# A change to a kernel

A Trainium2 kernel in raw Bass. Each change is traced through the code before it is run; then its result is given, and at the end why.

## The inputs

From the reference program:

~~~python
D_MODEL = 1024
BATCH = 1
SEQ = 512
DEPTH = 2
DEC_BATCH = 8
DEC_SEQ = 4
PAST_LEN = 1024
PAGE_SIZE = 128
D_MIX = D_MODEL
A_WIDTH = D_MIX // 2
A_HD = 64
A_HEADS = A_WIDTH // A_HD
A_KV = 2
A_G = A_HEADS // A_KV
CMP_BLOCK = 64
TOPK = 16
WINDOW = 512
Q_BLOCK = 64
ROPE_THETA = 10000.0
FORCE = float(A_G + 1)
M_WIDTH = D_MIX - A_WIDTH
M_HEADS = 4
M_DV = M_WIDTH // M_HEADS
M_DK = M_DV // 2
M_CHUNK = 64
D_FF = ((8 * D_MODEL) // 3 + 127) // 128 * 128
CONV_W = 3
EPS = 1e-6
IN_SPLITS = (A_HEADS * A_HD, 2 * A_KV * A_HD, 2 * A_KV * A_HD, 2 * A_KV * A_HD, 3 * A_HEADS,
             M_HEADS * M_DK, M_HEADS * M_DK, M_WIDTH, M_WIDTH, 2 * M_HEADS)
IN_WIDTH = sum(IN_SPLITS)
kernel_name = 'nsa_mlstm_convffn_hybrid_step'
F32 = jnp.float32
~~~

The reference program's inputs, by name, type and shape:

~~~text
x_prompt: float32 [1, 512, 1024]
x_sample: float32 [8, 4, 1024]
cache_cmp_kv: float32 [2, 80, 128, 2, 2, 64]
cache_sel_kv: float32 [2, 80, 128, 2, 2, 64]
cache_win_kv: float32 [2, 8, 512, 2, 2, 64]
state_mlstm_C: float32 [2, 8, 4, 64, 128]
state_mlstm_n: float32 [2, 8, 4, 64]
state_mlstm_m: float32 [2, 8, 4]
state_ffn_conv: float32 [2, 8, 2, 2816]
page_table: int32 [8, 8]
c_prompt: float32 [1, 1024]
c_sample: float32 [8, 1024]
norm1_g: float32 [2, 1024]
norm2_g: float32 [2, 1024]
w_mod: float32 [2, 1024, 6144]
b_mod: float32 [2, 6144]
w_in: float32 [2, 1024, 2848]
b_if: float32 [2, 8]
mlstm_norm_g: float32 [2, 512]
w_out: float32 [2, 1024, 1024]
w_up: float32 [2, 1024, 5632]
w_conv: float32 [2, 3, 2816]
b_conv: float32 [2, 2816]
w_down: float32 [2, 2816, 1024]
final_g: float32 [1024]
~~~

## The kernel

This version passes the check below. Parts that the changes do not touch are left out, as marked.

~~~python
import numpy as np
import concourse.bass as bass
from concourse import mybir
from contextlib import ExitStack
D = 1024
SEQ = 512
DEPTH = 2
NB = 8
NT = 4
PAST = 1024
PAGE = 128
N_PHYS = 80
HD = 64
# ... lines 14 to 21 left out
FF = 2816
EPS = 1e-6
KC = D // 128
TS = NB * NT
TT = SEQ + TS
HALF = TT // 2
PT_ = SEQ // 128
NPG = PAST // PAGE
NEG = -1e30
C_Q, C_KC, C_KS, C_KW, C_G = 0, 512, 768, 1024, 1280
C_MQ, C_MK, C_MV, C_MO, C_IF = 1304, 1560, 1816, 2328, 2840
IN_W = 2848
IN_SLABS = [(512 * i, min(512, IN_W - 512 * i)) for i in range(6)]
FC = FF // 128
U = 16
UPW = 2 + SEQ + NB * (NT + 2)
# ... lines 38 to 41 left out
def shape_constants():
# ... lines 43 to 49 left out
    half = HD // 2
# ... lines 51 to 72 left out
    tb, tt = np.arange(TS) // NT, np.arange(TS) % NT
# ... lines 74 to 92 left out
    sb = np.full((128, TS), NEG, f)
# ... lines 94 to 97 left out
    it[:TS] = tb[:, None] == np.arange(NB)[None, :]
    c["inbatchT"] = it
    lt = np.zeros((128, NB), f)
    lt[:TS] = (tb[:, None] == np.arange(NB)[None, :]) & (tt[:, None] == NT - 1)
    c["lastT"] = lt
    return [np.ascontiguousarray(c[n].reshape(128, -1), dtype=f) for n in _NAMES + _SEQ_NAMES]
# ... lines 104 to 109 stand in the diff
    X = mybir.AxisListType.X
    (y_p, y_s, p_cmp, p_sel, p_win, p_C, p_n, p_m, p_conv,
     s_cmp, s_sel, s_win, s_C, s_n, s_m, s_conv) = O
    ctx = ExitStack()
# ... lines 114 to 119 stand in the diff
            K[n] = cst[:, at:at + w]
            at += w
        ident, ones = K["ident"], K["ones"]
        def view(name, pattern, **kw):
# ... lines 124 to 137 stand in the diff
        colsA = sb("colsA", [128, 64])
        colsB = sb("colsB", [128, 96])
        rows_bc = sb("rows_bc", [128, 512 + 8])
        rstd = sb("rstd", [128, TT])
        gates = sb("gates", [128, PT_, 24])
        gates_s = sb("gates_s", [TS, 24])
# ... lines 144 to 148 left out
        ps = [ctx.enter_context(nc.psum_tensor(f"ps{i}", [128, 512], F)) for i in range(8)]
        class carve:
            def __init__(self, region):
                self.r, self.at = region, 0
            def __call__(self, *shape):
                n = int(np.prod(shape))
                a = self.r[:, self.at:self.at + n]
                self.at += n
                assert self.at <= self.r.shape[1], (self.at, self.r.shape)
                if len(shape) == 1:
                    return a
                names = "abcd"[:len(shape)]
                return a.rearrange(f"p ({' '.join(names)}) -> p {' '.join(names)}",
                                   **{names[i]: shape[i] for i in range(1, len(shape))})
# ... lines 163 to 167 left out
        sq = w(2, TT)
# ... lines 169 to 206 left out
        w = carve(work)
        Qm, kwb, Es, Ws = w(NB, TS), w(NB, DK), w(TS), w(TS)
        hs, hs2, h_small = w(512), w(512), w(32)
        nd = w(DV + 1)
        kws = w(MH * DK)[0:TS, :]
# ... lines 212 to 225 stand in the diff
        class Signal:
            def __init__(self, name, per_iter, trips=1, credit=0):
                self.sem = ctx.enter_context(nc.semaphore(name))
                self.name, self.per_iter, self.trips, self.credit = name, per_iter, trips, credit
            def at(self, k, L=0, j=0):
                k = k + self.credit
                assert not isinstance(k, int) or k >= 1, self.name
                return L * (self.per_iter * self.trips) + j * self.per_iter + k
        sig = Signal
# ... lines 235 to 238 left out
        PRO_LOADS = 16 * 6
        pro_silu, pro_ct = ctx.enter_context(nc.semaphore("c_silu")), ctx.enter_context(nc.semaphore("c_transposed"))
        pro_xt = ctx.enter_context(nc.semaphore("x_transposed"))
# ... lines 242 to 260 stand in the diff
            s, m = i % NSLAB, PARTS[stage]
            return L * (16 * dmas[s]) + j * (16 * m) + 16 * (first_dma[stage, s] + m * (i // NSLAB + 1))
        mod_acc, mod_copy = sig("mod_accumulated", 3, 4), sig("mod_part_copied", 3, 4)
        rows_in = ctx.enter_context(nc.semaphore("layer_rows_loaded"))
        ROWS_PER_LAYER = 16 * 10
# ... lines 266 to 272 stand in the diff
        dp_acc, dp_copy = sig("decode_parts_accumulated", 6), sig("decode_parts_copied", 6)
        in_acc = sig("in_accumulated", N_IN)
# ... lines 275 to 281 stand in the diff
        ml_num, ml_numc = sig("mlstm_num", MH), sig("mlstm_num_copied", MH)
        ml_kw, k_scaled, roped = sig("mlstm_kw_ready", 1), sig("mlstm_k_scaled", 1), sig("roped", 1)
# ... lines 284 to 311 left out
        st_in = ctx.enter_context(nc.semaphore("decode_state_loaded"))
        ms_g, ms_E, ms_W = sig("dec_neg_g_spread", MH), sig("dec_decay_masked", MH), sig("dec_decay_exp", MH)
# ... lines 314 to 325 stand in the diff
        def _(sp):
            wmod = A["w_mod"].rearrange("l (k p) n -> l p k n", p=128)
            win = A["w_in"].rearrange("l (k p) n -> l p k n", p=128)
            wout = A["w_out"].rearrange("l (k p) n -> l p k n", p=128)
            wup = A["w_up"].rearrange("l (k p) (h n) -> l p k h n", p=128, h=2)
            wdn = A["w_down"].rearrange("l (k p) n -> l p k n", p=128)
            sp.wait_ge(load_in, PRO_LOADS)
            flat = lambda a: a.rearrange("l n p a k d -> (l n) p (a k d)")
            cmp_pool, sel_pool = flat(A["cache_cmp_kv"]), flat(A["cache_sel_kv"])
            with sp.Fori(0, DEPTH) as L:
                def pages(dst, src, b, sem):
                    for p in range(NPG):
                        pg = sp.value_load(pages_sb[0:1, NPG * b + p:NPG * b + p + 1], min_val=0, max_val=N_PHYS - 1)
                        sp.dma_start(dst[:, p, :], src[bass.ds(pg + L * N_PHYS, 1)].squeeze(0)).then_inc(sem, 16)
                def load(stage, i, copies, j=0):
                    s = i % NSLAB
                    sp.wait_ge(slab_out[s], L * uses[s] + j + (first_use[stage, s] + i // NSLAB) + 1)
                    for dst, src in copies:
                        sp.dma_start(dst, src).then_inc(slab_in[s], 16)
                def sl(i, n, wd):
                    return slab[i % NSLAB][:, 0:n * wd].rearrange("p (k n) -> p k n", k=n)
# ... lines 347 to 351 left out
                for b in range(NB):
# ... lines 353 to 358 left out
                    if b >= 2:
                        sp.wait_ge(d_cm.sem, d_cm.at(b - 1, L))
                        stand_alone(sp)
                    pages(cpg[b % 2], cmp_pool, b, cpg_in[b % 2])
                for b in (4, 5):
                    sp.wait_ge(d_cm.sem, d_cm.at(b + 3, L))
                    stand_alone(sp)
                    pages(spg[b], sel_pool, b, spg_in[b // 2])
                sp.wait_ge(mx_t.sem, mx_t.at(8, L))
                stand_alone(sp)
                for b in (6, 7):
# ... lines 370 to 380 stand in the diff
            def idn(n):
                return ident[0:n, 0:n]
            for s in range(NSLAB):
                pe.sem_inc(slab_out[s], 1)
# ... lines 385 to 389 left out
            for k in range(KC):
# ... lines 391 to 395 left out
                tr(ps[2 * (k % 3) + 1][:, 0:TS], crow2[0:TS, 128 * k:128 * k + 128], idn(TS)).then_inc(pro_xt, 1)
            def norm_sums(S, L=0, frees=None):
                for k in range(KC):
                    pe.wait_ge(S["sq"].sem, S["sq"].at(k + 1, L))
                    for b in range(2):
                        ins = mm(ps[b][:, 0:HALF], ones, sq[:, k % 2, HALF * b:HALF * b + HALF],
                                 start=k == 0, stop=k == KC - 1)
                        if frees is not None and k == 0 and b == 0:
                            ins.then_inc(slab_out[frees], 1)
                    ins.then_inc(S["used"].sem, 1)
            with pe.Fori(0, DEPTH) as L:
# ... lines 407 to 412 left out
                tr(ps[6][:, 64:160], rowsB[0:96, :], idn(96)).then_inc(rows_tr.sem, 1)
                sel9 = K["sum32"][:, 0:9]
                with pe.Fori(0, 4) as j:
                    def part(i):
                        pe.wait_ge(slab_in[i % NSLAB], slab_loads("mod", i, L, j))
                        wv = slab[i][:, :].rearrange("p (k n) -> p k n", k=8)
                        for r in range(2):
                            for q in range(4):
# ... lines 421 to 423 left out
                                if k == 0 and i == 1:
                                    ins.then_inc(slab_out[0], 1)
                        ins.then_inc(mod_acc.sem, 1)
                    def gather(i):
# ... lines 428 to 431 left out
                        if i < 2:
                            ins.then_inc(slab_out[i + 1], 1)
# ... lines 434 to 455 left out
                for i, (c0, cw) in enumerate(IN_SLABS):
                    pe.wait_ge(slab_in[i % NSLAB], slab_loads("in", i, L))
                    wv = slab[i % NSLAB][:, 0:8 * cw].rearrange("p (k n) -> p k n", k=8)
# ... lines 459 to 663 left out
                for j in range(2):
# ... lines 665 to 670 left out
                    for br in range(2):
                        for b in range(4):
# ... lines 673 to 677 left out
                            for half in range(2 - br):
                                if nkt >= 2:
                                    pe.wait_ge(d_ktc.sem, d_ktc.at(nkt - 1, L, j))
                                for i in range(4):
                                    src = kv_[:, 4 * half + i, 0:128]
# ... lines 683 to 739 left out
                for h in range(MH):
# ... lines 741 to 759 left out
                    for half in range(2):
                        if h or half:
                            pe.wait_ge(ms_Cc.sem, ms_Cc.at(2 * h + half, L))
# ... lines 763 to 773 left out
                ins.then_inc(ms_t.sem, 1)
# ... lines 775 to 777 left out
                for c in range(8):
                    i = c // 4
                    if c % 4 == 0:
                        pe.wait_ge(slab_in[i % NSLAB], slab_loads("out", i, L))
                    if c >= 4:
                        pe.wait_ge(o_add.sem, o_add.at(c - 3, L))
                    wv = slab[i][:, :].rearrange("p (k n) -> p k n", k=8)
                    for k in range(KC):
                        for b in range(2):
                            ins = mm(ps[2 * (c % 4) + b][:, 0:HALF], wv[:, k, 128 * (c % 4):128 * (c % 4) + 128],
                                     xnT[:, k, HALF * b:HALF * b + HALF], start=k == 0, stop=k == KC - 1)
                            if c == 4 and k == 0 and b == 0:
                                ins.then_inc(slab_out[0], 1)
# ... lines 791 to 797 left out
                for c in range(FC):
                    ins = tr(ps[2][:, 16 * c:16 * c + 16], csrow[0:16, 128 * c:128 * c + 128], idn(16))
                ins.then_inc(cv_t.sem, 1)
# ... lines 801 to 851 stand in the diff
            norm_sums(dict(sq=final_sq, used=final_used))
            pe.wait_ge(final_xn.sem, final_xn.at(KC))
# ... lines 854 to 861 left out
        def bc(ap, axis, n):
            a = ap.unsqueeze(axis)
            shape = list(a.shape)
# ... lines 865 to 869 left out
        def _(act):
# ... lines 871 to 874 left out
            for k in range(KC):
                act.wait_ge(pro_xt, k + 1)
                A_(xT[:, k, 0:SEQ], ps[2 * (k % 3)][:, :], ACT.Copy).then_inc(pro_copy_p, 1)
            def norm_act(S, L=0):
                for k in range(KC):
                    if k >= 2:
                        act.wait_ge(S["used"].sem, S["used"].at(k - 1, L))
                    A_(sq[:, k % 2, :], xT[:, k, :], ACT.Square).then_inc(S["sq"].sem, 1)
# ... lines 883 to 889 left out
            with act.Fori(0, DEPTH) as L:
# ... lines 891 to 893 left out
                with act.Fori(0, 4) as j:
                    for i in range(3):
                        act.wait_ge(mod_acc.sem, mod_acc.at(i + 1, L, j))
                        A_(modp[:, i, :], ps[i][:, :], ACT.Copy).then_inc(mod_copy.sem, 1)
# ... lines 898 to 905 left out
                for at, n in enumerate(IN_ORDER):
                    i, t = divmod(n, 5)
                    c0, cw = IN_SLABS[i]
                    if n % 2 == 0:
                        M = 128 if t < 4 else TS
                        dst = proj[:, t, c0:c0 + cw] if t < 4 else proj_s[:, c0:c0 + cw]
                        act.wait_ge(in_acc.sem, in_acc.at(at + 1, L))
                        A_(dst, ps[n % 8][0:M, 0:cw], ACT.Copy).then_inc(in_act.sem, 1)
                    if t == 3:
# ... lines 915 to 917 left out
                        A_(dpart[:, i % 2, 0:cw], ps[(n + 1) % 8][:, 0:cw], ACT.Copy).then_inc(dp_copy.sem, 1)
# ... lines 919 to 978 left out
                with act.Fori(0, 4) as j:
# ... lines 980 to 986 left out
                    def copy(u):
# ... lines 988 to 991 left out
                        A_(PTb[:, u % 2, 0:nk], ps[3 + u % 2][:, 0:nk], ACT.Copy).then_inc(a_tc.sem, 1)
                    A_(qs[0:64, 0, :], TH[0:64, bass.ds(j, 1), :].squeeze(1), ACT.Copy)
                    A_(qs[0:64, 1, :], TH[0:64, bass.ds(j + 4, 1), :].squeeze(1), ACT.Copy).then_inc(q_stage.sem, 1)
# ... lines 995 to 1002 left out
                for n in range(8):
                    act.wait_ge(mx_t.sem, mx_t.at(n + 1, L))
                    A_(xnT[:, n, 0:SEQ], ps[n % 4][:, :], ACT.Copy).then_inc(mx_c.sem, 1)
# ... lines 1006 to 1008 left out
                for j in range(2):
                    act.wait_ge(d_csub.sem, d_csub.at(1, L, j))
                    A_(imp[:, 0:16], ps[4][:, 0:16], ACT.Exp, bias=small[:, 0:1], accum_out=small[:, 1:2]).then_inc(d_cexp.sem, 1)
                    for n in range(8):
                        act.wait_ge(d_kt.sem, d_kt.at(n + 1, L, j))
                        A_(KT[:, n // 2 % 2, 512 * (n % 2):512 * (n % 2) + 512], ps[n % 2][:, :], ACT.Copy).then_inc(d_ktc.sem, 1)
                    act.wait_ge(d_ct.sem, d_ct.at(1, L, j))
                    A_(PTc[0:64, :], ps[3][0:64, 0:128], ACT.Copy).then_inc(d_ctc.sem, 1)
                    for br in range(2):
                        nt = (8, 4)[br]
                        if br == 1:
                            for n in range(8, 12):
                                act.wait_ge(d_kt.sem, d_kt.at(n + 1, L, j))
                                A_(KT[:, n % 2, 0:512], ps[n % 2][:, :], ACT.Copy).then_inc(d_ktc.sem, 1)
# ... lines 1023 to 1029 left out
                        A_(PTs[0:TS, 8, :], ps[3][0:TS, 128:256], ACT.Copy).then_inc(d_ptc.sem, 1)
# ... lines 1031 to 1046 left out
                stand_alone(act)
                norm_act(NRM["n2"], L)
                modulate(NRM["n2"], 24, L)
# ... lines 1050 to 1073 stand in the diff
            norm_act(dict(sq=final_sq, used=final_used, var=final_var, root=final_sqrt))
            for n in range(10):
                M = 128 if n < 8 else TS
                act.wait_ge(final_tr.sem, final_tr.at(n + 1))
                A_(ybuf[0:M, n, :], ps[4 + n % 4][0:M, :], ACT.Copy).then_inc(final_copy.sem, 1)
        @block.vector
        def _(dve):
            V = nc.vector
            tt, ts_, stt, cp, red = V.tensor_tensor, V.tensor_scalar, V.scalar_tensor_tensor, V.tensor_copy, V.tensor_reduce
            drain = dve.drain
            for s in (u_cv, u_h, y_add):
                dve.sem_inc(s.sem, s.credit)
# ... lines 1086 to 1089 left out
            for k in range(KC):
                dve.wait_ge(pro_xt, k + 1)
                cp(xT[:, k, SEQ:TT], ps[2 * (k % 3) + 1][:, 0:TS]).then_inc(pro_copy_s, 1)
            def norm_rstd(S, L=0):
                dve.wait_ge(S["used"].sem, S["used"].at(KC, L))
                ts_(rstd[:, 0:HALF], ps[0][:, 0:HALF], 1.0 / D, EPS, ALU.mult, ALU.add)
                ts_(rstd[:, HALF:TT], ps[1][:, 0:HALF], 1.0 / D, EPS, ALU.mult, ALU.add).then_inc(S["var"].sem, 1)
# ... lines 1097 to 1099 left out
            def norm_dve(S, norm, scale, shift, L):
                stt(scale_n[:, :, :], modT[:, scale:scale + KC, :], 1.0, bc(colsA[:, norm:norm + KC], 2, 9), ALU.add, ALU.mult)
                norm_rstd(S, L)
                for k in range(KC):
                    tt(xnT[:, k, :], xT[:, k, :], rstd[:, :], ALU.mult).then_inc(S["xr"].sem, 1)
# ... lines 1105 to 1109 left out
            with dve.Fori(0, DEPTH) as L:
# ... lines 1111 to 1125 left out
                for at, n in enumerate(IN_ORDER):
                    i, t = divmod(n, 5)
                    c0, cw = IN_SLABS[i]
                    if n % 2 == 1:
                        M = 128 if t < 4 else TS
                        dst = proj[:, t, c0:c0 + cw] if t < 4 else proj_s[:, c0:c0 + cw]
                        dve.wait_ge(in_acc.sem, in_acc.at(at + 1, L))
                        cp(dst, ps[n % 8][0:M, 0:cw]).then_inc(in_dve.sem, 1)
# ... lines 1134 to 1138 left out
                tt(proj_s[:, C_IF:C_IF + 8], proj_s[:, C_IF:C_IF + 8], rows_bc[0:TS, 512:520], ALU.add).then_inc(if_ready.sem, 1)
# ... lines 1140 to 1346 left out
                for j in range(2):
                    for k in range(KV):
                        src = qTs[64 * k:64 * k + 64, :, bass.ds(j * 16, 16)].rearrange("p g (b t) -> p b g t", b=4)
# ... lines 1350 to 1405 left out
                    tt(aTs[:, :, :].rearrange("p a b -> p (a b)"), aTs[:, :, :].rearrange("p a b -> p (a b)"),
                                 ps[3][:, 256:384], ALU.add).then_inc(d_add.sem, 1)
# ... lines 1408 to 1421 left out
                for h in range(MH):
# ... lines 1423 to 1428 left out
                    tt(Es[0:TS, :], ps[0][0:TS, 0:TS], K["samebatch"][0:TS, :], ALU.add).then_inc(ms_E.sem, 1)
# ... lines 1430 to 1444 left out
                    for half in range(2):
# ... lines 1446 to 1449 left out
                        dve.wait_ge(ms_C.sem, ms_C.at(2 * h + half + 1, L))
                        tt(Cn[:, r, h, :], Cn[:, r, h, :], ps[4][0:64, :].rearrange("p (b d) -> p b d", b=4), ALU.add)
                        tt(nn[:, r, h], nn[:, r, h], ps[5][0:64, 0:4], ALU.add).then_inc(ms_Cc.sem, 1)
# ... lines 1453 to 1458 left out
                ts_(h_small[0:TS, 8:12], h_small[0:TS, 4:8], 1.0 / DV, EPS, ALU.mult, ALU.add).then_inc(hs_var.sem, 1)
# ... lines 1460 to 1470 left out
                dve.wait_ge(ms_t.sem, ms_t.at(1, L))
                cp(xnT[:, 4:8, SEQ:TT], ps[0][:, 0:128].rearrange("p (c t) -> p c t", c=4))
                cp(xnT[:, 0:4, SEQ:TT], aTs[:, :, :])
                dve.drain().then_inc(stage_done, 1)
                dve.wait_ge(stage_done, stage_end(12, L))
                stand_alone(dve)
                def residual(cx, lo, hi, mod):
# ... lines 1478 to 1484 stand in the diff
                    stt(x_[:, HALF:SEQ], hi[:, 0:SEQ - HALF], gp, x_[:, HALF:SEQ], ALU.mult, ALU.add)
                    drain()
                    return tt(x_[:, SEQ:TT], x_[:, SEQ:TT], tmp, ALU.add)
                for c in range(8):
                    dve.wait_ge(o_acc.sem, o_acc.at(c + 1, L))
                    residual(c, ps[2 * (c % 4)], ps[2 * (c % 4) + 1], 16 + c).then_inc(o_add.sem, 1)
# ... lines 1491 to 1494 left out
                norm_dve(NRM["n2"], 8, 32, 24, L)
                dve.wait_ge(cv_t.sem, cv_t.at(1, L))
                cp(convS[:, :, :].rearrange("p c n -> p (c n)"), ps[2][:, 0:16 * FC])
                V.memset(up[:, :, 0:2], 0.0)
# ... lines 1499 to 1506 stand in the diff
                    cp(up[:, s, 2 + SEQ:UPW].rearrange("p (b t) -> p b t", b=NB)[:, :, 0:2],
                       hist.rearrange("p (b t) -> p b t", b=NB))
                    for w_ in range(3):
# ... lines 1510 to 1516 stand in the diff
                    stt(cv[:, s, 0:n], up[:, s, 1:1 + n], cwt[:, 3 * s + 1:3 * s + 2], cv[:, s, 0:n], ALU.mult, ALU.add)
                    ul = uLast[:, cix, :] if one else uLast[:, cix, :].squeeze(1)
                    cp(ul[:, 0:2], up[:, s, SEQ:SEQ + 2])
# ... lines 1520 to 1553 stand in the diff
            norm_rstd(dict(used=final_used, var=final_var, root=final_sqrt))
            for k in range(KC):
                stt(xnT[:, k, :], xT[:, k, :], colsB[:, 88 + k:89 + k], rstd[:, :], ALU.mult, ALU.mult).then_inc(final_xn.sem, 1)
        @block.gpsimd
        def _(pool):
            ld = pool.dma_start
            pool.dma_start(cst[:, :], A["shape_constants"][:, 0:sum(_WIDTHS)]).then_inc(load_in, 16)
# ... lines 1561 to 1568 left out
            with pool.Fori(0, DEPTH) as L:
                def put(dst, src):
                    n_st[0] += 16
                    return pool.dma_start(dst, src).then_inc(stored, 16)
# ... lines 1573 to 1579 left out
                row = lambda name: A[name][L, :]
                for dst, src in ((rowsA[0:8, :], r8(row("norm1_g"))), (rowsA[8:16, :], r8(row("norm2_g"))),
# ... lines 1582 to 1588 left out
                    pool.dma_start(dst, src, allow_slow_non_contiguous=True).then_inc(rows_in, 16)
# ... lines 1590 to 1595 left out
                pool.wait_ge(ml_rows.sem, ml_rows.at(1, L))
# ... lines 1597 to 1671 left out
            for n in range(10):
                t, hf = n // 2, n % 2
                pool.wait_ge(final_copy.sem, final_copy.at(n + 1))
                dst = y_p[0, 128 * t:128 * t + 128, 512 * hf:512 * hf + 512] if t < 4 else \
# ... lines 1676 to 1704 left out
~~~

## The check

Each version is built for the chip and then run in the instruction-level simulator with its race detector on. The run must end, and the outputs must be finite and agree with the reference within bounds. A version can fail by a data race, a semaphore race, a deadlock, NaN or inf, wrong values, a read of memory that it has not written, or a refusal by the build. The simulator fills memory that was never written with NaN and refuses most reads of bytes that still belong to an earlier tile. The race detector takes semaphore waits and drains, with what follows from them, as order. Queue order serves between TensorE's matmuls and transposes, except in the row-tile case below; on another engine it does not order a compute instruction's write after an earlier compute instruction's read, whatever the distance. It also counts as data races, when nothing orders them, two engines on one PSUM bank and 32-partition quadrant, reads included; two matmuls from different row tiles of one tiling mode into one bank and quadrant; and two Pool instructions in which different Q7 cores both read or both write the same 16 partitions, the cores being counted from each operand's start partition. A wait on an engine's compute instruction covers its earlier compute instructions. Most reads of SBUF or PSUM bytes last written under another tensor's name are refused, padding included.

## Change 1, to the kernel above

~~~diff
--- before.py
+++ after.py
@@ -104,6 +104,7 @@
 _WIDTHS = [a.shape[1] for a in shape_constants()][:len(_NAMES)]
 def trunk_program(nc, A, O):
     F = mybir.dt.float32
+    FR = mybir.dt.float32r
     I32 = mybir.dt.int32
     ACT = mybir.ActivationFunctionType
     ALU = mybir.AluOpType
@@ -114,6 +115,14 @@
     with ctx:
         def sb(name, shape, dt=F):
             return ctx.enter_context(nc.sbuf_tensor(name, shape, dt))
+        rounded = {}
+        def sb_both(name, shape):
+            t = sb(name, shape)
+            n = 4 * int(np.prod(shape[1:]))
+            rounded[name] = nc.alloc_sbuf_tensor_at(name + "_r", shape, FR, offset=nc.sbuf_base - n)
+            return t
+        def fr(a):
+            return bass.AP(tensor=rounded[a.tensor.name], offset=a.offset, ap=a.ap)
         cst = sb("shape_constants", [128, sum(_WIDTHS)])
         at, K = 0, {}
         for n, w in zip(_NAMES, _WIDTHS):
@@ -124,14 +133,14 @@
             return K[name].rearrange(pattern, **kw)
         cos, sin = view("cos", "p (t d) -> p t d", t=5), view("sin", "p (t d) -> p t d", t=5)
         xT = sb("xT", [128, KC, TT])
-        xnT = sb("xnT", [128, KC, TT])
+        xnT = sb_both("xnT", [128, KC, TT])
         NSLAB = 3
-        slab = [sb(f"slab{i}", [128, 4096]) for i in range(NSLAB)]
-        big = sb("big", [128, 12288])
+        slab = [sb_both(f"slab{i}", [128, 4096]) for i in range(NSLAB)]
+        big = sb_both("big", [128, 12288])
         proj = big[:, 0:PT_ * IN_W].rearrange("p (t n) -> p t n", t=PT_)
-        hT = big[:, 0:FC * TT].rearrange("p (c n) -> p c n", c=FC)
-        proj_s = sb("proj_s", [TS, IN_W])
-        work = sb("work", [128, 10496])
+        side = sb_both("side", [128, IN_W])
+        proj_s = side[0:TS, :]
+        work = sb_both("work", [128, 10496])
         cT = sb("cT", [128, KC, 32])
         modT = sb("modT", [128, 48, 9])
         scale_n = sb("scale_n", [128, KC, 9])
@@ -212,14 +221,22 @@
         awl = w(NB, MH)
         gq = sb("gq", [128, 2, 3])
         gq_now = sb("gq_now", [128, 3])
+        w = carve(big)
+        hiU = w(2, 8, 2, 128)
+        hiD = w(4, D)
+        hid = w(4, TT)
+        convS = w(FC, 16)
+        uLast = w(FC, 18)
+        cv = w(2, UPW)
+        w = carve(side)
+        hiH = w(4, TT)
         w = carve(work)
         w.at = 2 * TT
-        convS = w(FC, 16)
-        uLast = w(FC, 18)
-        up, cv = w(2, UPW), w(2, UPW)
-        cwt, cbias = w(6), w(2)
+        up = w(2, UPW)
+        cwt, cbias, tail_g = w(6), w(2), w(TS)
+        hiX = w(KC, TT)
         ulrow = w(FF)
-        csrow = w(FF)
+        csrow = ulrow
         passed = ctx.enter_context(nc.semaphore("register_waits_passed"))
         def stand_alone(eng):
             eng.sem_inc(passed, 1)
@@ -242,19 +259,18 @@
         pro_copy_p, pro_copy_s = ctx.enter_context(nc.semaphore("x_copied_prompt")), ctx.enter_context(nc.semaphore("x_copied_decode"))
         load_in = ctx.enter_context(nc.semaphore("prologue_loaded"))
         final_sq, final_used = sig("final_squared", KC), sig("final_square_summed", KC)
-        final_sum, final_var, final_sqrt, final_rstd = (sig("final_sum", 1), sig("final_var", 1),
-                                                        sig("final_sqrt", 1), sig("final_rstd", 1))
+        final_var, final_sqrt = sig("final_var", 1), sig("final_sqrt", 1)
         final_tr, final_copy, final_xn = sig("final_transposed", 10), sig("final_copied", 10), sig("final_scaled", KC)
         stored = ctx.enter_context(nc.semaphore("outputs_stored"))
-        STAGES = [("mod", 12), ("in", 6), ("pages", 3), ("out", 2), ("up", 11), ("down", 8)]
-        PARTS = {"mod": 1, "in": 1, "pages": 0, "out": 1, "up": 2, "down": 1}
+        STAGES = [("mod", (4, 4, 4)), ("in", (2, 2, 2)), ("pages", (1, 1, 1)), ("out", (1, 1, 0)), ("ffn", (5, 6, 6))]
+        PARTS = {"mod": 1, "in": 1, "pages": 0, "out": 1, "ffn": 2}
         uses, dmas = [0] * NSLAB, [0] * NSLAB
         first_use, first_dma = {}, {}
         for name, n in STAGES:
             for s in range(NSLAB):
                 first_use[name, s], first_dma[name, s] = uses[s], dmas[s]
-                uses[s] += len(range(s, n, NSLAB))
-                dmas[s] += PARTS[name] * len(range(s, n, NSLAB))
+                uses[s] += n[s]
+                dmas[s] += PARTS[name] * n[s]
         slab_in = [ctx.enter_context(nc.semaphore(f"slab{s}_loaded")) for s in range(NSLAB)]
         slab_out = [ctx.enter_context(nc.semaphore(f"slab{s}_used")) for s in range(NSLAB)]
         def slab_loads(stage, i, L, j=0):
@@ -266,7 +282,7 @@
         rows_tr = sig("rows_transposed", 1)
         NRM = {}
         for nm in ("n1", "n2"):
-            NRM[nm] = dict(sq=sig(nm + "_squared", KC), used=sig(nm + "_square_summed", KC), sum=sig(nm + "_sum", 1),
+            NRM[nm] = dict(sq=sig(nm + "_squared", KC), used=sig(nm + "_square_summed", KC),
                            var=sig(nm + "_var", 1), root=sig(nm + "_sqrt", 1), xr=sig(nm + "_scaled", KC))
         N_IN = 6 * 5
         IN_ORDER = [n for i in range(6) for n in ([5 * i, 5 * i - 1] if i else [0]) + [5 * i + t for t in (1, 2, 3)]] + [N_IN - 1]
@@ -275,7 +291,7 @@
         in_act, in_dve = sig("in_copied_act", N_IN // 2), sig("in_copied_dve", N_IN // 2)
         if_ready, if_tr = sig("if_gates_ready", 1), sig("if_gates_transposed", 1)
         ml_abs, ml_ln = sig("forget_abs", 1), sig("forget_ln", 1)
-        ml_rows, ml_exp, ml_colt, ml_col = sig("mlstm_rows_ready", 1), sig("mlstm_rows_exp", 1), sig("mlstm_cols_transposed", 1), sig("mlstm_cols_ready", 1)
+        ml_rows, ml_exp, ml_colt = sig("mlstm_rows_ready", 1), sig("mlstm_rows_exp", 1), sig("mlstm_cols_transposed", 1)
         mt_tr, mt_cp = sig("mlstm_heads_transposed", 9), sig("mlstm_heads_copied", 9)
         ml_g, ml_qk = sig("neg_g_spread", MH), sig("mlstm_qk", MH * 4)
         ml_diag, ml_E, ml_W = sig("mlstm_diag_masked", MH), sig("mlstm_decay_ready", MH * 4), sig("mlstm_w_ready", MH * 4)
@@ -314,12 +330,16 @@
         ms_Wd, ms_num, ms_numc = sig("dec_w_ready", MH), sig("dec_num", MH), sig("dec_num_copied", MH)
         ms_C, ms_Cc = sig("dec_state", MH * 2), sig("dec_state_copied", MH * 2)
         ms_dec = sig("dec_decay_spread", 1)
-        ms_t, ms_tc = sig("dec_mix_transposed", 1), sig("dec_mix_copied", 1)
+        ms_t = sig("dec_mix_transposed", 1)
         o_acc, o_add = sig("out_accumulated", 8), sig("out_added", 8)
         cv_in, cv_t = ctx.enter_context(nc.semaphore("conv_history_loaded")), sig("history_transposed", 1)
-        u_acc, u_cp, u_cv, u_si, u_h = (sig("up_accumulated", 22), sig("u_copied", 22), sig("conv_done", 22, credit=2),
-                                        sig("silu_done", 22), sig("hidden_done", 22, credit=2))
-        y_acc, y_add = sig("down_accumulated", 8), sig("down_added", 8, credit=3)
+        NG = 5
+        u_acc, g_acc, u_cp = sig("u_accumulated", FC), sig("gate_accumulated", FC), sig("u_copied", FC)
+        u_cv, u_si, u_h = sig("conv_done", FC, credit=2), sig("silu_done", FC), sig("hidden_done", FC, credit=1)
+        w_hi, w_lo, h_hi, h_lo = sig("up_w_high", FC), sig("up_w_low", FC), sig("hidden_high", FC), sig("hidden_low", FC)
+        x_hi, x_lo = sig("x_high", KC), sig("x_low", KC)
+        d_hi, d_lo = sig("down_w_high", 2 * (NG + 1)), sig("down_w_low", 2 * (NG + 1))
+        y_acc, y_add = sig("down_accumulated", 8 * (NG + 1)), sig("down_added", 8 * (NG + 1), credit=2)
         ul_t, ul_c = sig("tail_transposed", FC), sig("tail_copied", FC)
         block = ctx.enter_context(nc.Block())
         @block.sync
@@ -370,11 +390,19 @@
                     pages(spg[b], sel_pool, b, spg_in[b // 2])
                 for i in range(2):
                     load("out", i, [(sl(i, 8, 512), wout[L, :, :, 512 * i:512 * i + 512])])
-                for i in range(11):
-                    dst = slab[i % NSLAB][:, :].rearrange("p (k h n) -> p k h n", k=8, h=2)
-                    load("up", i, [(dst[:, :, h, :], wup[L, :, :, h, 256 * i:256 * i + 256]) for h in range(2)])
-                for i in range(8):
-                    load("down", i, [(sl(i, FC, 128), wdn[L, :, :, 128 * i:128 * i + 128])])
+                def up_copies(c, q):
+                    dst = slab[(1, 0)[c]][:, :]
+                    dst = dst.rearrange("p (k h n) -> p k h n", k=8, h=2)
+                    return [(dst[:, :, h, :], wup[L, :, :, h, q]) for h in range(2)]
+                def down_copies(row, n):
+                    dst = slab[2][:, 0:2 * n * D].rearrange("p (k n) -> p k n", n=D)
+                    return [(dst[:, n * i:n * i + n, :], wdn[L, :, row(n * i), :]) for i in range(2)]
+                load("ffn", 1, up_copies(0, slice(0, 256)))
+                with sp.Fori(0, NG) as j:
+                    load("ffn", 0, up_copies(1, bass.ds(j * 512 + 256, 256)), j)
+                    load("ffn", 2, down_copies(lambda k: bass.ds(j * 4 + k, 2), 2), j)
+                    load("ffn", 4, up_copies(0, bass.ds(j * 512 + 512, 256)), j)
+                load("ffn", 17, down_copies(lambda k: slice(4 * NG + k, 4 * NG + k + 1), 1))
         @block.tensor
         def _(pe):
             mm, tr = nc.tensor.matmul, nc.tensor.transpose
@@ -801,51 +829,62 @@
                 pe.drain().then_inc(stage_done, 1)
                 pe.wait_ge(stage_done, stage_end(14, L))
                 stand_alone(pe)
-                def up_slab(i, j=0):
-                    pe.wait_ge(slab_in[i % NSLAB], slab_loads("up", i, L, j))
-                    wv = slab[i % NSLAB][:, :].rearrange("p (k h n) -> p k h n", k=8, h=2)
-                    for cc in range(2):
-                        c = 2 * i + cc
-                        pe.wait_ge(u_h.sem, u_h.at(c - 1 + j * 6, L))
-                        for h in range(2):
-                            for k in range(KC):
+                def up(q, half, first=False, frees=None):
+                    lo = slab[1 - q // 2][:, :].rearrange("p (k h n) -> p k h n", k=8, h=2)
+                    cc = 128 * (q % 2)
+                    for k in range(KC):
+                        if first:
+                            pe.wait_ge(x_lo.sem, x_lo.at(k + 1, L))
+                        wh, wl = fr(hiU[:, q % 2, k, half, :]), fr(lo[:, k, half, cc:cc + 128])
+                        for n, (wt, x) in enumerate(((wh, hiX), (wh, xnT), (wl, hiX))):
+                            for b in range(2):
+                                ins = mm(ps[2 * half + b][:, 0:HALF], wt, fr(x[:, k, HALF * b:HALF * b + HALF]),
+                                         start=k == 0 and n == 0, stop=k == KC - 1 and n == 2)
+                                if frees is not None and k == 0 and n == 0 and b == 0:
+                                    ins.then_inc(slab_out[frees], 1)
+                    ins.then_inc((u_acc, g_acc)[half].sem, 1)
+                def down(n_k, g=0, frees=None):
+                    pe.wait_ge(h_lo.sem, h_lo.at(n_k + 4 * g, L))
+                    pe.wait_ge(d_lo.sem, d_lo.at(2 + 2 * g, L))
+                    lo = slab[2][:, :].rearrange("p (k n) -> p k n", n=D)
+                    for c in range(8):
+                        pe.wait_ge(y_add.sem, y_add.at(c - 1 + 8 * g, L))
+                        for k in range(n_k):
+                            wh, wl = fr(hiD[:, k, 128 * c:128 * c + 128]), fr(lo[:, k, 128 * c:128 * c + 128])
+                            for n, (wt, x) in enumerate(((wh, hiH), (wh, hid), (wl, hiH))):
                                 for b in range(2):
-                                    ins = mm(ps[4 * (c % 2) + 2 * h + b][:, 0:HALF], wv[:, k, h, 128 * cc:128 * cc + 128],
-                                             xnT[:, k, HALF * b:HALF * b + HALF], start=k == 0, stop=k == KC - 1)
-                                    if i not in (0, 9) and cc == 0 and h == 0 and k == 0 and b == 0:
-                                        ins.then_inc(slab_out[(i - 1) % NSLAB], 1)
-                        ins.then_inc(u_acc.sem, 1)
-                with pe.Fori(0, 3) as j:
-                    for i in range(3):
-                        up_slab(i, j)
+                                    ins = mm(ps[4 + 2 * (c % 2) + b][:, 0:HALF], wt, fr(x[:, k, HALF * b:HALF * b + HALF]),
+                                             start=k == 0 and n == 0, stop=k == n_k - 1 and n == 2)
+                                    if frees is not None and c == 0 and k == 0 and n == 0 and b == 0:
+                                        ins.then_inc(slab_out[frees], 1)
+                        ins.then_inc(y_acc.sem, 1)
                     pe.drain().then_inc(slab_out[2], 1)
-                for i in (9, 10):
-                    up_slab(i)
-                pe.wait_ge(u_h.sem, u_h.at(FC, L))
-                stand_alone(pe)
-                pe.drain().then_inc(slab_out[10 % NSLAB], 1)
-                def down_slab(c, j=0):
-                    pe.wait_ge(slab_in[c % NSLAB], slab_loads("down", c, L, j))
-                    pe.wait_ge(y_add.sem, y_add.at(c - 2 + j * 3, L))
-                    wv = slab[c % NSLAB][:, 0:FC * 128].rearrange("p (k n) -> p k n", k=FC)
-                    for k in range(FC):
-                        for b in range(2):
-                            ins = mm(ps[2 * (c % 3) + b][:, 0:HALF], wv[:, k, :], hT[:, k, HALF * b:HALF * b + HALF],
-                                     start=k == 0, stop=k == FC - 1)
-                            if c not in (0, 6) and k == 0 and b == 0:
-                                ins.then_inc(slab_out[(c - 1) % NSLAB], 1)
-                    ins.then_inc(y_acc.sem, 1)
-                with pe.Fori(0, 2) as j:
-                    for c in range(3):
-                        down_slab(c, j)
-                    pe.drain().then_inc(slab_out[2], 1)
-                for c in (6, 7):
-                    down_slab(c)
-                pe.drain().then_inc(slab_out[7 % NSLAB], 1)
+                pe.wait_ge(w_lo.sem, w_lo.at(1, L))
+                up(0, 0, first=True)
+                with pe.Fori(0, NG) as j:
+                    for q in range(4):
+                        if q:
+                            pe.wait_ge(w_lo.sem, w_lo.at(q + 1 + 4 * j, L))
+                            pe.wait_ge(u_cp.sem, u_cp.at(q + 4 * j, L))
+                            up(q, 0, frees=1 if q == 2 else None)
+                        pe.wait_ge(u_h.sem, u_h.at(q + 4 * j, L))
+                        up(q, 1)
+                    pe.wait_ge(w_lo.sem, w_lo.at(5 + 4 * j, L))
+                    pe.wait_ge(u_cp.sem, u_cp.at(4 + 4 * j, L))
+                    up(0, 0, frees=0)
+                    down(4, j)
+                pe.wait_ge(u_h.sem, u_h.at(4 * NG, L))
+                up(0, 1)
+                pe.wait_ge(w_lo.sem, w_lo.at(FC, L))
+                pe.wait_ge(u_cp.sem, u_cp.at(FC - 1, L))
+                up(1, 0)
+                pe.wait_ge(u_h.sem, u_h.at(FC - 1, L))
+                up(1, 1)
+                down(2, NG, frees=1)
                 for c in range(FC):
                     if c >= 2:
                         pe.wait_ge(ul_c.sem, ul_c.at(c - 1, L))
-                    tr(ps[6 + c % 2][0:18, 0:128], uLast[:, c, :], ident).then_inc(ul_t.sem, 1)
+                    tr(ps[c % 2][0:18, 0:128], uLast[:, c, :], ident).then_inc(ul_t.sem, 1)
                 pe.drain().then_inc(stage_done, 1)
                 pe.wait_ge(stage_done, stage_end(15, L))
                 stand_alone(pe)
@@ -1050,24 +1089,56 @@
                 act.drain().then_inc(stage_done, 1)
                 act.wait_ge(stage_done, stage_end(14, L))
                 stand_alone(act)
-                def u_chunk(c, cd, j=0):
-                    s = c % 2
-                    act.wait_ge(u_acc.sem, u_acc.at(c + 1 + j * 6, L))
-                    act.wait_ge(u_cv.sem, u_cv.at(c - 1 + j * 6, L))
-                    A_(up[:, s, 2:2 + HALF], ps[4 * s][:, 0:HALF], ACT.Copy)
-                    A_(up[:, s, 2 + HALF:2 + SEQ], ps[4 * s + 1][:, 0:SEQ - HALF], ACT.Copy)
+                def split_w(q, cd, wait=True):
+                    src = slab[1 - q % 4 // 2][:, :].rearrange("p (k h n) -> p k h n", k=8, h=2)
+                    cc = 128 * (q % 2)
+                    if wait:
+                        act.wait_ge(g_acc.sem, g_acc.at(cd - 1, L))
+                    A_(fr(hiU[:, q % 2, :, :, :]), src[:, :, :, cc:cc + 128], ACT.Copy).then_inc(w_hi.sem, 1)
+                def u_chunk(s, cd):
+                    act.wait_ge(u_acc.sem, u_acc.at(cd + 1, L))
+                    act.wait_ge(u_cv.sem, u_cv.at(cd - 1, L))
+                    A_(up[:, s, 2:2 + HALF], ps[0][:, 0:HALF], ACT.Copy)
+                    A_(up[:, s, 2 + HALF:2 + SEQ], ps[1][:, 0:SEQ - HALF], ACT.Copy)
                     A_(up[:, s, 2 + SEQ:UPW].rearrange("p (b t) -> p b t", b=NB)[:, :, 2:],
-                                ps[4 * s + 1][:, SEQ - HALF:HALF].rearrange("p (b t) -> p b t", b=NB), ACT.Copy).then_inc(u_cp.sem, 1)
-                    act.wait_ge(u_cv.sem, u_cv.at(c + 1 + j * 6, L))
+                       ps[1][:, SEQ - HALF:HALF].rearrange("p (b t) -> p b t", b=NB), ACT.Copy).then_inc(u_cp.sem, 1)
+                    act.wait_ge(u_cv.sem, u_cv.at(cd + 1, L))
                     A_(cv[:, s, 0:UPW - 2], cv[:, s, 0:UPW - 2], ACT.Silu, bias=cbias[:, s:s + 1]).then_inc(u_si.sem, 1)
-                with act.Fori(0, 3) as j:
-                    for c in range(6):
-                        u_chunk(c, j * 6 + c, j)
-                for c in range(18, FC):
-                    u_chunk(c, c)
+                def split_h(q, cd):
+                    act.wait_ge(u_h.sem, u_h.at(cd + 1, L))
+                    A_(fr(hiH[:, q, :]), hid[:, q, :], ACT.Copy).then_inc(h_hi.sem, 1)
+                def split_down(part, n_k):
+                    A_(fr(hiD[:, n_k * part:n_k * part + n_k, :]),
+                       slab[2][:, n_k * D * part:n_k * D * (part + 1)].rearrange("p (k n) -> p k n", k=n_k), ACT.Copy
+                       ).then_inc(d_hi.sem, 1)
+                act.wait_ge(slab_in[1], slab_loads("ffn", 1, L))
+                split_w(0, 0, False)
+                for k in range(KC):
+                    A_(fr(hiX[:, k, :]), xnT[:, k, :], ACT.Copy).then_inc(x_hi.sem, 1)
+                split_w(1, 1, False)
+                with act.Fori(0, NG) as j:
+                    for q in range(4):
+                        cd = j * 4 + q
+                        u_chunk(q % 2, cd)
+                        if q % 2 == 0:
+                            i = (0, 4)[q // 2]
+                            act.wait_ge(slab_in[i % NSLAB], slab_loads("ffn", i, L, j))
+                        split_w(q + 2, cd + 2)
+                        split_h(q, cd)
+                        if q == 1:
+                            act.wait_ge(slab_in[2], slab_loads("ffn", 2, L, j))
+                        if q in (1, 2):
+                            split_down(q - 1, 2)
+                for q in range(2):
+                    u_chunk(q, 4 * NG + q)
+                    if q == 0:
+                        act.wait_ge(slab_in[2], slab_loads("ffn", 17, L))
+                        for part in range(2):
+                            split_down(part, 1)
+                    split_h(q, 4 * NG + q)
                 for c in range(FC):
                     act.wait_ge(ul_t.sem, ul_t.at(c + 1, L))
-                    A_(ulrow[0:18, 128 * c:128 * c + 128], ps[6 + c % 2][0:18, 0:128], ACT.Copy).then_inc(ul_c.sem, 1)
+                    A_(ulrow[0:18, 128 * c:128 * c + 128], ps[c % 2][0:18, 0:128], ACT.Copy).then_inc(ul_c.sem, 1)
                 act.drain().then_inc(stage_done, 1)
                 act.wait_ge(stage_done, stage_end(15, L))
                 stand_alone(act)
@@ -1478,7 +1549,7 @@
                     x_ = xT[:, cx, :].squeeze(1) if not isinstance(cx, int) else xT[:, cx, :]
                     gp = modT[:, mod, 0:1] if isinstance(cx, int) else modT[:, mod, 0:1].squeeze(1)
                     gs = modT[:, mod, 1:9] if isinstance(cx, int) else modT[:, mod, 1:9].squeeze(1)
-                    tmp = up[:, 0, 0:TS]
+                    tmp = tail_g
                     tt(tmp.rearrange("p (b t) -> p b t", b=NB), hi[:, SEQ - HALF:HALF].rearrange("p (b t) -> p b t", b=NB),
                        bc(gs, 2, NT), ALU.mult)
                     stt(x_[:, 0:HALF], lo[:, 0:HALF], gp, x_[:, 0:HALF], ALU.mult, ALU.add)
@@ -1499,8 +1570,7 @@
                 dve.drain().then_inc(stage_done, 1)
                 dve.wait_ge(stage_done, stage_end(14, L))
                 stand_alone(dve)
-                def hidden(c, cd, j=0):
-                    s = c % 2
+                def conv(s, cd):
                     one = isinstance(cd, int)
                     cix = cd if one else bass.ds(cd, 1)
                     hist = convS[:, cix, :] if one else convS[:, cix, :].squeeze(1)
@@ -1510,7 +1580,7 @@
                         cp(cwt[:, 3 * s + w_:3 * s + w_ + 1], colsB[:, bass.ds(cd + FC * w_, 1)])
                     cp(cbias[:, s:s + 1], colsB[:, bass.ds(cd + 66, 1)])
                     drain()
-                    dve.wait_ge(u_cp.sem, u_cp.at(c + 1 + j * 6, L))
+                    dve.wait_ge(u_cp.sem, u_cp.at(cd + 1, L))
                     n = UPW - 2
                     ts_(cv[:, s, 0:n], up[:, s, 0:n], cwt[:, 3 * s:3 * s + 1], None, ALU.mult)
                     drain()
@@ -1520,34 +1590,60 @@
                     cp(ul[:, 2:18].rearrange("p (b t) -> p b t", b=NB),
                        up[:, s, 2 + SEQ:UPW].rearrange("p (b t) -> p b t", b=NB)[:, :, 4:6])
                     drain()
-                    stt(cv[:, s, 0:n], up[:, s, 2:2 + n], cwt[:, 3 * s + 2:3 * s + 3], cv[:, s, 0:n], ALU.mult, ALU.add).then_inc(u_cv.sem, 1)
-                    dve.wait_ge(u_si.sem, u_si.at(c + 1 + j * 6, L))
-                    g0, g1 = ps[4 * s + 2], ps[4 * s + 3]
-                    h_ = hT[:, cix, :] if one else hT[:, cix, :].squeeze(1)
-                    tt(h_[:, 0:HALF], g0[:, 0:HALF], cv[:, s, 0:HALF], ALU.mult)
-                    tt(h_[:, HALF:SEQ], g1[:, 0:SEQ - HALF], cv[:, s, HALF:SEQ], ALU.mult)
-                    tt(h_[:, SEQ:TT].rearrange("p (b t) -> p b t", b=NB),
-                               g1[:, SEQ - HALF:HALF].rearrange("p (b t) -> p b t", b=NB),
-                               cv[:, s, 2 + SEQ:UPW].rearrange("p (b t) -> p b t", b=NB)[:, :, 0:4], ALU.mult).then_inc(u_h.sem, 1)
-                with dve.Fori(0, 3) as j:
-                    for c in range(6):
-                        hidden(c, j * 6 + c, j)
-                    drain()
-                for c in range(18, FC):
-                    hidden(c, c)
-                drain()
-                def down(c, cd, j=0):
-                    dve.wait_ge(y_acc.sem, y_acc.at(c + 1 + j * 3, L))
-                    one = isinstance(cd, int)
-                    r = residual(cd if one else bass.ds(cd, 1), ps[2 * (c % 3)], ps[2 * (c % 3) + 1],
-                                 40 + cd if one else bass.ds(cd + 40, 1))
-                    r.then_inc(y_add.sem, 1)
-                    drain()
-                with dve.Fori(0, 2) as j:
-                    for c in range(3):
-                        down(c, j * 3 + c, j)
-                for c in (6, 7):
-                    down(c, c)
+                    stt(cv[:, s, 0:n], up[:, s, 2:2 + n], cwt[:, 3 * s + 2:3 * s + 3], cv[:, s, 0:n], ALU.mult,
+                        ALU.add).then_inc(u_cv.sem, 1)
+                def hidden(q, cd):
+                    s = q % 2
+                    dve.wait_ge(u_si.sem, u_si.at(cd + 1, L))
+                    dve.wait_ge(g_acc.sem, g_acc.at(cd + 1, L))
+                    tt(hid[:, q, 0:HALF], ps[2][:, 0:HALF], cv[:, s, 0:HALF], ALU.mult)
+                    tt(hid[:, q, HALF:SEQ], ps[3][:, 0:SEQ - HALF], cv[:, s, HALF:SEQ], ALU.mult)
+                    tt(hid[:, q, SEQ:TT].rearrange("p (b t) -> p b t", b=NB),
+                       ps[3][:, SEQ - HALF:HALF].rearrange("p (b t) -> p b t", b=NB),
+                       cv[:, s, 2 + SEQ:UPW].rearrange("p (b t) -> p b t", b=NB)[:, :, 0:4], ALU.mult).then_inc(u_h.sem, 1)
+                def low(dst, hi):
+                    return tt(fr(dst), dst, fr(hi).bitcast(F), ALU.subtract)
+                def split_w(q, cd):
+                    src = slab[1 - q % 4 // 2][:, :].rearrange("p (k h n) -> p k h n", k=8, h=2)
+                    cc = 128 * (q % 2)
+                    dve.wait_ge(w_hi.sem, w_hi.at(cd + 1, L))
+                    low(src[:, :, :, cc:cc + 128], hiU[:, q % 2, :, :, :]).then_inc(w_lo.sem, 1)
+                def split_h(q, cd):
+                    dve.wait_ge(h_hi.sem, h_hi.at(cd + 1, L))
+                    low(hid[:, q, :], hiH[:, q, :]).then_inc(h_lo.sem, 1)
+                def split_down(part, n_k, g):
+                    dve.wait_ge(d_hi.sem, d_hi.at(2 * g + part + 1, L))
+                    low(slab[2][:, n_k * D * part:n_k * D * (part + 1)].rearrange("p (k n) -> p k n", k=n_k),
+                        hiD[:, n_k * part:n_k * part + n_k, :]).then_inc(d_lo.sem, 1)
+                def add_y(g):
+                    for c in range(8):
+                        dve.wait_ge(y_acc.sem, y_acc.at(8 * g + c + 1, L))
+                        b = 4 + 2 * (c % 2)
+                        residual(c, ps[b], ps[b + 1], 40 + c).then_inc(y_add.sem, 1)
+                        drain()
+                split_w(0, 0)
+                for k in range(KC):
+                    dve.wait_ge(x_hi.sem, x_hi.at(k + 1, L))
+                    low(xnT[:, k, :], hiX[:, k, :]).then_inc(x_lo.sem, 1)
+                split_w(1, 1)
+                with dve.Fori(0, NG) as j:
+                    for q in range(4):
+                        cd = j * 4 + q
+                        conv(q % 2, cd)
+                        hidden(q, cd)
+                        split_w(q + 2, cd + 2)
+                        split_h(q, cd)
+                        if q in (1, 2):
+                            split_down(q - 1, 2, j)
+                    add_y(j)
+                for q in range(2):
+                    conv(q, 4 * NG + q)
+                    if q == 0:
+                        for part in range(2):
+                            split_down(part, 1, NG)
+                    hidden(q, 4 * NG + q)
+                    split_h(q, 4 * NG + q)
+                add_y(NG)
                 dve.drain().then_inc(stage_done, 1)
                 dve.wait_ge(stage_done, stage_end(15, L))
                 stand_alone(dve)
~~~

### Trace

1. Hunks in order.
- Hunks 1 and 2: `FR`, `sb_both` (a second tensor `name_r` over the same bytes), `fr`.
- Hunk 3: `xnT`, `slab0..2`, `big`, `side`, `work` get aliases; `proj_s` moves into `side`; `hT` goes.
- Hunk 4: `hiU`, `hiD`, `hid`, `convS`, `uLast`, `cv` in `big`; `hiH` in `side`; `hiX`, `tail_g` in `work`; `csrow = ulrow`.
- Hunks 5 to 8: unused signals go; `STAGES` per slab, `ffn` (5, 6, 6); new `g_acc`, `w_hi/lo`, `h_hi/lo`, `x_hi/lo`, `d_hi/lo`; credits `u_h` 1, `y_add` 2.
- Hunk 9: SP `ffn` loads.
- Hunk 10: PE `up` in banks 0-3, `down` in banks 4-7, tail transposes in banks 0-1.
- Hunk 11: ACT high parts.
- Hunks 12 to 15: DVE `tail_g`, `conv`, `hidden`, low parts, `add_y`.

2. Space. `big`: 4096+4096+2176+352+396+1124 = 12240 ≤ 12288, with UPW = 562. `side`: 2176 ≤ 2848. `work`: 1088+1124+40+4352+2816 = 9420 ≤ 10496. The asserts hold. The alias offset `nc.sbuf_base - n` is a whole number of words; the allocator is not printed.

3. Slab counts. Slab 1 is freed by `frees=1` at q=2 (5 times) and by `down(2, NG, frees=1)`: 6. Slab 0: 5. Slab 2: 6 drains. All equal `STAGES`. `load("ffn", 4, …, j)` waits for first_use+2+j, the free of trip j. `load("ffn", 17)` waits for first_use+6, the drain of trip 4. `slab_loads("ffn", 17)` is 16·(first_dma+12), six loads of two DMAs. Each free rides on the first matmul after the slab's last reader, and matmuls complete in order. The ACT and DVE reads of the slab precede `w_lo`, which PE waited for.

4. Signal totals. `w_hi`, `w_lo`: 2+20 = 22. `u_acc`: 1+5·4+1 = 22. `g_acc`: 20+2. `d_hi`: 12. `y_acc`: 48. `h_lo`: 22. For `u_h` at chunk 0: at(0) = 1, met by the credit. For `y_add` at c=0: −1+2 = 1. Last `down`: `h_lo.at(22)`, `d_lo.at(12)`. Layer 1 values add `per_iter` to a count that holds the credit once, which agrees.

5. Deadlock? Trip 0: ACT `u_chunk(0)` needs `up(0,0)`, then `conv(0)`. ACT `split_w(2)` waits `g_acc.at(1)`, from `up(0,1)`, which needs only the credit. DVE `hidden(0)` needs `u_si` 1 and `g_acc` 1; DVE `split_w(2)` needs `w_hi` 3. PE q=1 needs `w_lo` 2 and `u_cp` 1. At q=2 ACT waits for load 4, freed by `up(2,0)`, which needs `w_lo` 3, issued at DVE q=0. At the trip's end PE waits `w_lo` 5 (DVE q=2), `u_cp` 4, `h_lo` 4, then `y_add` from `add_y(0)`. ACT meanwhile blocks on `u_cv` 5 and holds nothing PE needs. No cycle forms.

6. PSUM banks. Banks 0-1: `up(q,0)` waits `u_cp` of the previous chunk, whose increment sits on the last copy. Banks 2-3: `up(q,1)` waits `u_h.at(cd)`, which is `hidden(cd-1)`. Banks 4-7: `y_add.at(c-1+8g)` is the residual of c−2. The tail transposes into banks 0-1 follow `h_lo` 22, after `h_hi` 22, after ACT's last copy. One engine holds a bank at a time.

7. Cross-engine reuse. `hiU[q%2]`: `g_acc.at(cd-1)` is the gate of chunk cd−2, and PE waited for that chunk's `w_lo`, covering DVE's read. `hid` and `hiH` in trip j+1: `hidden` follows `add_y(j)`, whose last wait is `y_acc` 8(j+1), the end of `down`; ACT `split_h` follows `u_h`. `hiD` in the loop follows `split_h`. In the tail `split_down` follows `u_cv.at(21)`, `conv(20)`, after `add_y(4)`. `cv[:, s]` is rewritten by `conv(cd+2)` after its own `drain()`, covering the reads of `hidden(cd)`. These are ordered.

8. Same-engine neighbours. `low` on `hid` follows `h_hi`, after `u_h`, so its read is ordered. `hidden(q)` of the next trip follows the drains of `add_y`. `up[:, s]` is written by ACT after `u_cv.at(cd-1)`, `conv(cd-2)`. `conv` writes history into `up` after `u_si` waits in `hidden(cd-2)`. `tail_g` in `add_y` has a drain per chunk. In the out-projection loop the next `residual` writes `tail_g` after waiting `o_acc`; for c<4 that wait does not follow `o_add`, so is the write after `tt(x_[:, SEQ:TT], …, tmp)` ordered? The rest of that loop body is left out, and the change alters only the address. `csrow = ulrow`: the load of `csrow` and the store of `ulrow` are left out.

9. Names: is any byte read under a name other than that of its last write? First instruction of the stage on ACT: `split_w(0,0)` reads `slab1`, written by DMA as `slab1`, and writes `fr(hiU)` as `big_r`. DVE `low` reads `dst` as `slab1`, reads `fr(hi).bitcast(F)` as `big_r`, and writes `slab1_r`. PE reads `big_r` and `slab1_r`. Each column half is split once per load, and the next DMA rewrites every byte as `slab1`. `xnT`: written by `modulate`, read plain by ACT and `low`, then written as `xnT_r` and read so by PE. The next layer's `norm_dve` rewrites it plain before any read. `hid`: written plain, read plain, rewritten as `big_r`, read as `big_r`. Slab 2 in the tail: parts of one row, k=0,1, exactly those `down(2)` reads. The FFN stage is consistent.

10. After the stage, who reads bytes left under `_r`? `big` words 0 to 10367 become `proj` in layer 1, copied in whole before use. `side` rows 0-31 are rewritten as `proj_s`, all columns. Slabs are rewritten by `mod` loads over `slab[i][:, :]`. `work` words 2252 to 6603 stay `work_r` into layer 1 and the final stage. In layer 0 those buffers are first read with nothing written by an earlier FFN, so they must write before reading; only bytes set once in the prologue and kept would differ, and the old FFN carve overwrote part of that range too. No printed read is refused.

11. Operand legality. The matmuls take float32r for both operands, 128 columns by N=272, within a bank. ACT Copy and DVE subtract write float32r to SBUF; whether the build allows these outputs, or the four-dimension patterns of `split_w` (three free dims), stays a doubt. The new DMAs copy fp32 to fp32 tensors, so SP needs no cast. Register use grows on ACT and DVE with many `L`, `j` waits; the total cannot be formed.

12. Values. Chunk cd uses columns 128·cd: load 1 gives 0-255, load 0 gives 512j+256, load 4 gives 512j+512; trip 4 ends at 2816. Down rows 4j..4j+3, then 20, 21. The terms hi·hi + hi·lo + lo·hi drop only lo·lo. `add_y` adds gate times each partial sum, which is linear. `hiX` starts past `sq` and is written after stage 14.

13. Weighing. Counts, banks, names and indices close; no printed line gives a fault. The residual risks are a build refusal over the alias or float32r outputs, then an alias read in unseen lines. The riskiest new access is ACT's rewrite of `hiD` in the tail, closed by `act.wait_ge(u_cv.sem, u_cv.at(cd + 1, L))` in `u_chunk`. The forecast is a pass.

Verdict before the run: it passes the check (chance of passing: 57 in 100).

### Result

The version passed the check.

## Why change 1 passed

A near version read memory that it had not written, or went out of bounds:

~~~text
RuntimeError: Attempt to read data for sbuf tensor big (id: 16) accessed memory that's potentially conflicting with
  - big_r_53 (line 122, 
~~~

From that version to this one:

~~~diff
--- before.py
+++ after.py
@@ -1603,5 +1603,5 @@
                        cv[:, s, 2 + SEQ:UPW].rearrange("p (b t) -> p b t", b=NB)[:, :, 0:4], ALU.mult).then_inc(u_h.sem, 1)
                 def low(dst, hi):
-                    return tt(fr(dst), dst, hi, ALU.subtract)
+                    return tt(fr(dst), dst, fr(hi).bitcast(F), ALU.subtract)
                 def split_w(q, cd):
                     src = slab[1 - q % 4 // 2][:, :].rearrange("p (k h n) -> p k h n", k=8, h=2)
~~~

The most fragile place is tensor naming. `sb_both` puts a second tensor `name_r` over the same bytes, and the check's stated rule is that most reads of bytes last written under another tensor's name are refused.

ACT writes each high part through the alias, as in `A_(fr(hiU[:, q % 2, :, :, :]), src[:, :, :, cc:cc + 128], ACT.Copy)`, so the bytes of `hiU` belong to `big_r`. The DVE then subtracts them in `low`, where `fr(hi).bitcast(F)` keeps the read under `big_r`.

The near version had `tt(fr(dst), dst, hi, ALU.subtract)`, which reads `hi` as plain `big`. Its message names a read of `big` in conflict with `big_r_53`, but no instruction. The read is likely the first `low`, from DVE `split_w(0, 0)` on `hiU`, because the next calls take `hiX` from `work`.

The other operand, `dst`, is rightly read plain: its last writer is a DMA, the norm stage or `hidden`, under the plain name. PE reads every part through `fr`.

The rule comes from the check and the message. Both forms address the same bytes after the same `w_hi` wait, so the refusal likely concerns the simulator alone. A chip run of either form is not run.

The trace in hindsight. One sentence of step 3 is too wide: "Each free rides on the first matmul after the slab's last reader" holds for slabs 0 and 1 only, since slab 2 is freed by `pe.drain().then_inc(slab_out[2], 1)` and its ACT and DVE reads are covered by `d_lo`, not `w_lo`; the order holds all the same. Step 9 decided it: it followed aliases from write to read and named `fr(hi).bitcast(F)` as a read under `big_r`, the line the near version lacked. Step 13 ranked the tail rewrite of `hiD` as the riskiest access, though the near run broke on naming.

The result settles step 11's doubts for the build (float32r outputs, the patterns of `split_w`, registers), step 2's alias offset, and step 8's open questions on `tail_g` and `csrow`, for this check only.

Steps 8 and 10 rested on left-out lines, step 10 partly on inference about the `work` carves. Step 9 named `modulate` as writer of `xnT` although its body is not printed.

To carry over. When a change lays a second tensor name over existing SBUF bytes, list for every read the name under which those bytes were last written. Include the inputs of helper functions such as `low`, where one operand needs the alias and the other the plain name.
